# A change to a kernel

A Trainium2 kernel in Tile. Each change is traced through the code before it is run; then its result is given, and at the end why.

## The inputs

From the reference program:

~~~python
D_MODEL = 1024
BATCH = 1
SEQ = 1024
DEPTH = 2
GRID_W = 64
CTX_LEN = 256
HEAD_DIM = 64
SWA_HEADS = 6
SWA_KV_HEADS = 2
WINDOW = 128
GLB_HEADS = 6
GLB_KV_HEADS = 2
MLA_HEADS = 4
MLA_NOPE_DIM = 64
MLA_ROPE_DIM = 32
MLA_V_DIM = 64
MLA_Q_RANK = 256
MLA_KV_RANK = 128
MIX_WIDTH = (SWA_HEADS + GLB_HEADS) * HEAD_DIM + MLA_HEADS * MLA_V_DIM
BLOCK = 128
ROPE_THETA = 10000.0
N_EXPERTS = 16
N_GROUPS = 4
EXPERTS_PER_GROUP = N_EXPERTS // N_GROUPS
TOPK_GROUPS = 1
GROUP_SCORE_TOPK = 2
TOP_K = 2
D_EXPERT = 512
D_SHARED = 512
MOE_BLOCK = 128
EPS = 1e-6
NEG_INF = -1e30
IN_SPLIT_SIZES = (SWA_HEADS * HEAD_DIM, SWA_KV_HEADS * HEAD_DIM, SWA_KV_HEADS * HEAD_DIM,
                  GLB_HEADS * HEAD_DIM, GLB_KV_HEADS * HEAD_DIM, GLB_KV_HEADS * HEAD_DIM,
                  MLA_Q_RANK, MLA_KV_RANK, MLA_ROPE_DIM)
IN_WIDTH = sum(IN_SPLIT_SIZES)
IN_SPLIT_POINTS = tuple(int(p) for p in np.cumsum(IN_SPLIT_SIZES)[:-1])
_drawn_inputs = setup_inputs
def setup_inputs(seed: int = 0) -> dict:
    key = jax.random.key(seed)
    ks = jax.random.split(key, 26)
    L, D, E = DEPTH, D_MODEL, N_EXPERTS
    def nrm(k, shape, s):
        return jax.random.normal(k, shape, jnp.float32) * s
    return {
        "x": nrm(ks[0], (BATCH, SEQ, D), 1.0),
        "c": nrm(ks[1], (BATCH, D), 1.0),
        "ctx": nrm(ks[2], (BATCH, CTX_LEN, D), 1.0),
        "c_ctx": nrm(ks[3], (D,), 1.0),
        "w_mod": nrm(ks[4], (L, D, 6 * D), 0.5 * D ** -0.5),
        "b_mod": nrm(ks[5], (L, 6 * D), 0.02),
        "norm_mix_g": 1.0 + nrm(ks[6], (L, D), 0.1),
        "norm_ffn_g": 1.0 + nrm(ks[7], (L, D), 0.1),
        "w_in": nrm(ks[8], (L, D, IN_WIDTH), D ** -0.5),
        "w_out": nrm(ks[9], (L, MIX_WIDTH, D), MIX_WIDTH ** -0.5),
        "swa_sink": nrm(ks[10], (L, SWA_HEADS), 0.5),
        "glb_q_gain": 1.0 + nrm(ks[11], (L, HEAD_DIM), 0.1),
        "glb_k_gain": 1.0 + nrm(ks[12], (L, HEAD_DIM), 0.1),
        "mla_q_gain": 1.0 + nrm(ks[13], (L, MLA_Q_RANK), 0.1),
        "mla_w_uq": nrm(ks[14], (L, MLA_Q_RANK, MLA_HEADS * (MLA_NOPE_DIM + MLA_ROPE_DIM)), MLA_Q_RANK ** -0.5),
        "mla_kv_gain": 1.0 + nrm(ks[15], (L, MLA_KV_RANK), 0.1),
        "mla_w_ukv": nrm(ks[16], (L, MLA_KV_RANK, MLA_HEADS * (MLA_NOPE_DIM + MLA_V_DIM)), MLA_KV_RANK ** -0.5),
        "router_w": nrm(ks[17], (D, E), D ** -0.5),
        "router_bias": nrm(ks[18], (E,), 0.01),
        "exp_w_gate": nrm(ks[19], (L, E, D, D_EXPERT), D ** -0.5),
        "exp_w_up": nrm(ks[20], (L, E, D, D_EXPERT), D ** -0.5),
        "exp_w_down": nrm(ks[21], (L, E, D_EXPERT, D), D_EXPERT ** -0.5),
        "shr_w_gate": nrm(ks[22], (L, D, D_SHARED), D ** -0.5),
        "shr_w_up": nrm(ks[23], (L, D, D_SHARED), D ** -0.5),
        "shr_w_down": nrm(ks[24], (L, D_SHARED, D), D_SHARED ** -0.5),
        "final_norm_g": 1.0 + nrm(ks[25], (D,), 0.1),
    }
def setup_inputs(seed=0):
    import zlib
    import numpy as np
    out = dict(_drawn_inputs(seed))
    spreads = {}
    factors = {'swa_sink': 8.0, 'glb_q_gain': 5.028, 'glb_k_gain': 6.778, 'mla_q_gain': 4.125}
    for name, (base, spread) in spreads.items():
        noise = np.random.default_rng([zlib.crc32(name.encode()), seed]).standard_normal(out[name].shape)
        drawn = base * np.exp(spread * noise) if base else spread * noise
        out[name] = __import__('jax').numpy.asarray(drawn.astype(out[name].dtype))
    for name, factor in factors.items():
        out[name] = (out[name] * factor).astype(out[name].dtype)
    return out
~~~

## The kernel

This version passes the check below. Parts that the changes do not touch are left out, as marked.

~~~python
from contextlib import ExitStack
import numpy as np
import concourse.bass as bass
import concourse.tile as tile
from concourse import mybir
F32 = mybir.dt.float32
F32R = mybir.dt.float32r
BF16 = mybir.dt.bfloat16
I32 = mybir.dt.int32
AF = mybir.ActivationFunctionType
OP = mybir.AluOpType
AX = mybir.AxisListType
ET = mybir.EngineType
PSUM = bass.MemoryType.PSUM
DRAM = bass.MemoryType.DRAM
P = 128
D = 1024
KD = D // P
DEPTH = 2
NB = 10
NCB = 2
T = NB * P
CTX = NCB * P
E = 16
CAP = 256
OVF = 18
NSLOT = E * CAP + OVF * P
IN_W = 1696
GRP = ((0, 448), (448, 896), (896, 1280), (1280, 1696))
EPS = 1e-6
# ... lines 31 to 36 stand in the diff
for _n, _w in _CONST:
    COFF[_n] = (_o, _o + _w)
    _o += _w
CW = _o
def host_consts():
    c = {}
    i = np.arange(128)
    c["ident"] = np.eye(128)
    c["tri"] = (i[:, None] < i[None, :]) * 1.0
    sel = np.zeros((128, 2))
    for j in range(4):
        sel[32 * j, 0] = 1.0
        sel[32 * j + 1, 1] = 1.0
    c["sel"] = sel
    m = np.zeros((128, 3, 128))
    m[:, 0] = np.where(i[None, :] >= i[:, None], 0.0, NEG)
    m[:, 2] = np.where(i[None, :] <= i[:, None], 0.0, NEG)
    c["mask"] = np.concatenate([np.zeros((128, CTX)), m.reshape(128, 384)], axis=1)
    c["tok"] = i[:, None] + 128.0 * np.arange(NB)[None, :]
    c["iota"] = np.tile(np.arange(E), (128, 1))
    c["key16"] = np.tile(E - np.arange(E), (128, 1))
    c["key4"] = np.tile(4 - np.arange(4), (128, 1))
    c["lev"] = np.tile(128.0 * np.arange(8), (128, 1))
    c["blk"] = np.tile(np.arange(OVF), (128, 1))
    t = np.arange(1024).reshape(8, 128).T
    for d in (64, 32):
# ... lines 63 to 74 left out
class Net:
    def __init__(self, tc, I, out, dbg=None):
        self.tc, self.nc, self.I, self.out, self.dbg = tc, tc.nc, I, out, dbg or {}
        self.es = ExitStack()
    def pool(self, es, name, bufs=1, space=None):
        kw = {} if space is None else {"space": space}
        if space is None or space == PSUM:
            kw["reuse_waits"] = "tile"
        return es.enter_context(self.tc.tile_pool(name=name, bufs=bufs, **kw))
    def t(self, pool, tag, shape, dt=F32, bufs=None):
        kw = {} if bufs is None else {"bufs": bufs}
        return pool.tile(list(shape), dt, name=tag, tag=tag, **kw)
    def split(self, hi, lo, src):
        self.nc.scalar.copy(hi, src)
        self.nc.vector.tensor_tensor(lo, src, hi.bitcast(F32), op=OP.subtract)
    def mm3(self, ps, ah, al, bh, bl, start, stop):
        mm = self.nc.tensor.matmul
        mm(ps, ah, bh, start=start, stop=False)
        mm(ps, ah, bl, start=False, stop=False)
        mm(ps, al, bh, start=False, stop=stop)
    def rinv(self, pool, ss, n, w=1, tag="ri"):
        nc = self.nc
        ms = self.t(pool, tag + "m", [P, w])
        nc.vector.tensor_scalar(ms[:], ss, 1.0 / n, EPS, op0=OP.mult, op1=OP.add)
        r = self.t(pool, tag, [P, w])
        nc.gpsimd.tensor_tensor(r[:], ms[:], self.mhalf[:, 0:1].to_broadcast([P, w]), op=OP.pow)
        return r
    def const(self, pool, first, last):
        a, b = COFF[first][0], COFF[last][1]
        t = self.t(pool, "c_" + first, [P, b - a])
        self.nc.sync.dma_start(t[:], self.I["consts"][:, a:b])
# ... lines 106 to 109 left out
    def setup(self):
        nc, I = self.nc, self.I
        es = self.es
        self.cp = self.pool(es, "consts")
        self.dr = self.pool(es, "scratch", space=DRAM)
        cp = self.cp
        self.c = {}
        self.const(cp, "ident", "ident")
        tes = ExitStack()
        tp = self.pool(tes, "once")
        c2 = self.const(tp, "tri", "sel")
        self.ident = self.c["ident"]
# ... lines 122 to 133 left out
        craw = self.t(tp, "craw", [P, 2, KD])
        nc.scalar.dma_start(craw[:, 0], I["c"].rearrange("o (k p) -> p (o k)", p=P))
        nc.scalar.dma_start(craw[:, 1], I["c_ctx"].rearrange("(k p) -> p k", p=P))
# ... lines 137 to 139 left out
        rraw = self.t(tp, "rraw", [P, KD, E])
        nc.scalar.dma_start(rraw[:], I["router_w"].rearrange("(k p) e -> p k e", p=P))
        self.split(self.rw[:, :, 0:E], self.rw[:, :, E:2 * E], rraw[:])
        tes.close()
        self.rb = self.t(cp, "rb", [P, E])
        nc.scalar.dma_start(self.rb[:], I["router_bias"].partition_broadcast(P))
        self.mod = [[self.dr.tile([2, D], F32, name=f"mod{l}_{s}", tag=f"mod{l}_{s}") for s in range(6)]
                    for l in range(DEPTH)]
        d = lambda n, s, dt=F32: self.dr.tile(s, dt, name=n, tag=n)
        self.ys = d("ys", [NSLOT, D])
        self.h2 = d("h2", [T, D])
        self.S = []
        for l in range(DEPTH):
            self.S.append(dict(
                q=d(f"q{l}", [2, 6, P, T]), k=d(f"k{l}", [2, 2, P, T]),
                v=d(f"v{l}", [8, P, NB, P]), mq=d(f"mq{l}", [2, 4, 96, T]), mk=d(f"mk{l}", [2, 4, 96, T]),
                x=[d(f"x{l}_{b}", [P, D], F32) for b in range(NB)],
                h2=self.h2, xs=[d(f"xs{l}_{b}", [P, D], F32) for b in range(NB)],
                ys=self.ys, tok=d(f"tok{l}", [NSLOT, 1], F32)))
    def mods(self, pool, ps, l, c0, W, bufs=2, q=None):
        for f in self.mod_steps(pool, ps, l, c0, W, bufs, q):
            f()
    def mod_steps(self, pool, ps, l, c0, W, bufs, q):
        nc, I = self.nc, self.I
        q = q or nc.scalar
        st = {}
        def load():
            w = st["w"] = self.t(pool, "wmod", [P, KD, W], bufs=bufs)
            src = I["w_mod"][l, :, c0:c0 + W].rearrange("(k p) n -> p k n", p=P)
            nc.sync.dma_start(w[:, 0:4], src[:, 0:4])
            nc.sync.dma_start(w[:, 4:8], src[:, 4:8])
        def first():
            m = st["m"] = ps(self, "m1", [P, 512])
            for k in range(KD):
                j = 32 * (k % 4)
                nc.tensor.matmul(m[j:j + 32, 0:W], self.scT[:, k, :], st["w"][:, k, :], start=(k < 4), stop=(k >= 4))
        def parts():
            hl = st["hl"] = self.t(pool, "mhl", [P, 2, W], F32R, bufs=1)
            self.split(hl[:, 0], hl[:, 1], st["m"][:, 0:W])
        def fold():
            m2 = st["m2"] = ps(self, "m2", [P, 512])
            hl = st["hl"]
            nc.tensor.matmul(m2[0:2, 0:W], self.sel[:], hl[:, 0], start=True, stop=False)
            nc.tensor.matmul(m2[0:2, 0:W], self.sel[:], hl[:, 1], start=False, stop=True)
        def rows():
            row = self.t(pool, "mrow", [2, 3, W], bufs=1)
            q.dma_start(row[:, 0], I["b_mod"][l, c0:c0 + W].partition_broadcast(2))
            seg, at = divmod(c0, D)
            if seg in (1, 4):
                g = I["norm_mix_g" if seg == 1 else "norm_ffn_g"][l, at:at + W]
                q.dma_start(row[:, 2], g.partition_broadcast(2))
            nc.vector.tensor_tensor(row[:, 1], st["m2"][0:2, 0:W], row[:, 0], op=OP.add)
            if seg in (1, 4):
                nc.vector.scalar_tensor_tensor(row[:, 1], row[:, 1], 1.0, row[:, 2], op0=OP.add, op1=OP.mult)
            q.dma_start(self.mod[l][seg][:, at:at + W], row[:, 1])
        return [load, first, parts, fold, rows]
    def mrow(self, pool, tag, l, seg, s, bufs=1):
        t = self.t(pool, tag, [P, D], bufs=bufs)
        self.nc.scalar.dma_start(t[:], self.mod[l][seg][s, :].partition_broadcast(P))
        return t
    def norm_mod(self, pool, x, A, B, bufs=1):
        nc = self.nc
        junk = self.t(pool, "h", [P, D], bufs=bufs)
        ss = self.t(pool, "ss", [P, 1], bufs=2)
        nc.scalar.activation(junk[:], x, AF.Square, accum_out=ss[:])
        r = self.rinv(pool, ss[:], D)
        nc.vector.scalar_tensor_tensor(junk[:], x, r[:], A, op0=OP.mult, op1=OP.mult)
        nc.vector.tensor_tensor(junk[:], junk[:], B, op=OP.add)
        return junk
    def transp8(self, hT, h, ps):
        nc = self.nc
        for g in range(2):
            tp = ps(self, "tp", [P, 4, P])
            for j in range(4):
                k = 4 * g + j
                nc.tensor.transpose(tp[:, j], h[:, k * P:(k + 1) * P], self.ident)
            self.split(hT[:, 0, 4 * g:4 * g + 4], hT[:, 1, 4 * g:4 * g + 4], tp[:])
    def combine(self, pool, l, b, gate, tag="h", bufs=2):
        nc, S = self.nc, self.S[l]
        x = self.t(pool, "x", [P, D], bufs=bufs - 1)
        nc.sync.dma_start(x[:], S["xs"][b])
        y = []
        for j in range(2):
            y.append(self.t(pool, tag, [P, D], bufs=bufs))
            nc.gpsimd.indirect_dma_start(
                out=y[j][:], out_offset=None, in_=S["ys"][:, :],
# ... lines 226 to 228 left out
        nc.vector.scalar_tensor_tensor(a[:], a[:], self.wts[:, b, 1:2], y[0][:], op0=OP.mult, op1=OP.add)
        nc.vector.tensor_tensor(a[:], a[:], gate, op=OP.mult)
        nc.vector.tensor_tensor(x[:], x[:], a[:], op=OP.add)
# ... lines 232 to 242 left out
        nc.vector.tensor_tensor(out, src, cb, op=OP.mult)
        nc.vector.tensor_tensor(out, out, tmp, op=OP.add)
    def qkv(self, l):
        nc, I, tc = self.nc, self.I, self.tc
        S = self.S[l]
        es = ExitStack()
        with es:
            wp = self.pool(es, "qkvw")
# ... lines 251 to 260 left out
            rp = self.pool(es, "qkvr")
            hp = self.pool(es, "qkvh")
            wh, wl = {}, {}
            for g, (a, b) in enumerate(GRP):
                for kh in range(2):
                    w = b - a
                    raw = self.t(rp, "raw", [P, 4, 448], bufs=2)
# ... lines 268 to 273 left out
            raw = self.t(rp, "raw", [P, 4, 448], bufs=2)
# ... lines 275 to 277 left out
            raw = self.t(rp, "raw", [P, 4, 448], bufs=2)
            raw = raw[:].rearrange("p a b -> p (a b)")[:, 0:512]
# ... lines 280 to 299 left out
            def front(b):
# ... lines 301 to 307 left out
                if l == 0:
                    x = self.t(hp, "x", [P, D], bufs=1)
                    src = I["x"][0, (b - NCB) * P:(b - NCB + 1) * P] if lat else I["ctx"][0, b * P:(b + 1) * P]
# ... lines 311 to 316 left out
            def trans(h):
                hT = self.t(hp, "hT", [P, 2, KD, P], F32R, bufs=2)
                self.transp8(hT, h, ps)
                return hT
            hT = trans(front(0))
            for b in range(NB):
# ... lines 323 to 325 left out
                if b + 1 < NB:
                    hT = trans(h)
# ... lines 328 to 341 left out
    def block_qkv(self, hp, ps, l, b, pg, uq, ukv, gq, gm, gt, tables):
        nc, S = self.nc, self.S[l]
# ... lines 344 to 406 left out
        tp = ps(self, "aux", [P, 4, P])
# ... lines 408 to 431 left out
        def pairs(name, srcs):
            n = len(srcs)
            HT = self.t(hp, "sT", [P, 2, 4, P], F32R, bufs=2)
            tp = ps(self, "aux", [P, 4, P])
# ... lines 436 to 449 left out
        for name, M in (("mq", MQ), ("mk", MK)):
# ... lines 451 to 453 left out
            tp = ps(self, "aux", [P, 4, P])
# ... lines 455 to 459 left out
    def attention(self, l, yT, extra):
        nc, I = self.nc, self.I
        S = self.S[l]
        es = ExitStack()
        with es:
# ... lines 465 to 486 left out
            with self.tc.manual_schedule(engines={ET.PE, ET.Activation, ET.DVE, ET.Pool}):
                todo = []
                lag = []
                for n in range(len(units) + 3):
# ... lines 491 to 499 left out
                    for i in range(parts):
                        if i == min(LAG, parts - 1) and n >= 1:
                            left = todo[done:]
                            todo = left + lag
# ... lines 504 to 512 left out
                    todo = todo[done:]
# ... lines 514 to 548 left out
    def load_head(self, ap, l, h, old):
        nc, S = self.nc, self.S[l]
        L = dict(old) if old else {}
        if h < 12:
            g = h // 6
            kv = (h % 6) // 3
            if h % 3 == 0:
# ... lines 556 to 560 left out
                V = self.t(ap, "V", [P, NB, P], F32R, bufs=2)
# ... lines 562 to 569 left out
        else:
# ... lines 571 to 577 left out
            V = self.t(ap, "V", [P, NB, P], F32R, bufs=2)
# ... lines 579 to 581 left out
    def softmax(self, ap, pp, l, h, qb, L, Pd, sk):
# ... lines 583 to 596 left out
        def score(dst, a, b):
            mm = nc.tensor.matmul
            if mla:
                self.mm3(dst, Q[0:96, 0, qs], Q[0:96, 1, qs], K[0:96, 0, a:b], K[0:96, 1, a:b], True, True)
            else:
                mm(dst, Q[:, 0, qs], K[:, 0, a:b], start=True, stop=False)
                mm(dst, Q[0:64, 0, qs], K[0:64, 1, a:b], start=False, stop=True)
        w = CTX + nl
        def swa_score():
# ... lines 606 to 615 left out
            if qb == NCB:
# ... lines 617 to 620 left out
            for i, (a, b, m) in enumerate(mk):
                nc.vector.tensor_tensor_reduce(sm[:, a:b], pl[:, a:b], mask[:, m:m + b - a], -1.0, init,
                                               OP.add, OP.min, st[:, i:i + 1])
# ... lines 624 to 660 left out
        def norm():
            st, p = d["st"], d["p"]
            tot = st[:, 4:5]
            if nl and not swa:
                tot = st[:, 10:11]
                nc.gpsimd.tensor_tensor(tot, st[:, 4:5], st[:, 5:6], op=OP.add)
            nc.vector.reciprocal(st[:, 11:12], tot)
            nc.gpsimd.tensor_tensor(p[:, 0:w], p[:, 0:w], st[:, 11:12].to_broadcast([P, w]), op=OP.mult)
        return {"sl": sl, "sc": sc, "mx": mx, "exp": exp, "norm": norm}
    def pv(self, ap, pp, yT, h, r, L, Pd):
        nc = self.nc
        V = L["V"]
        q0, q1 = r
        nq = q1 - q0
        lat = q0 >= NCB
        swa = h < 6
        tiles = [(kb, q0, q1) for kb in range(NCB)]
        if lat:
            for kb in range(NCB, NB):
# ... lines 680 to 683 left out
                if a < b:
                    tiles.append((kb, a, b))
        st = {}
        def trans(i):
            kb, a, b = tiles[i]
            tp = st["tp", i] = self.t(pp, "tp", [P, 4, P], bufs=2)
            for qb in range(a, b):
                p, k0 = Pd[qb]
                c = kb * P if kb < NCB else CTX + kb * P - k0
                nc.tensor.transpose(tp[:, qb - a], p[:, c:c + P], self.ident)
        def split(i):
            kb, a, b = tiles[i]
            pt = st[i] = self.t(ap, "pt", [P, 2, 4, P], F32R, bufs=4)
            n = b - a
            self.split(pt[:, 0, 0:n], pt[:, 1, 0:n], st["tp", i][:, 0:n])
        def prod(i):
# ... lines 700 to 709 left out
            if i == len(tiles) - 1:
# ... lines 711 to 715 left out
                nc.gpsimd.tensor_tensor(yT[z:z + 64, h // 2, q0 * P:q1 * P], yt[:, 0, 0:w], yt[:, 1, 0:w], op=OP.add)
        def pv(i):
            self.prods.append(lambda: prod(i))
            if len(self.prods) > 2:
                self.prods.pop(0)()
        return [dict(t=lambda i=i: trans(i), split=lambda i=i: split(i), pv=lambda i=i: pv(i))
                for i in range(len(tiles))]
    def wout(self, l, yT):
        nc, I = self.nc, self.I
        S = self.S[l]
        last = l == DEPTH - 1
        es = ExitStack()
        with es:
            wp = self.pool(es, "wo")
            pp = self.pool(es, "wop", space=PSUM)
            rp = self.pool(es, "wor")
            PSB = {"tp": 2, "o": 2, "lg": 2}
            ps = lambda s, tag, shape: s.t(pp, tag, shape, bufs=PSB[tag])
            w = {}
            for k in range(4):
                raw = self.t(rp, "raw", [P, 2, D], bufs=3)
                nc.sync.dma_start(raw[:], I["w_out"][l, k * 256:(k + 1) * 256].rearrange("(k p) n -> p k n", p=P))
                w[k] = self.t(wp, f"wo{k}", [P, 2, 2, D], F32R)
                self.split(w[k][:, 0], w[k][:, 1], raw[:])
            for b in range(NCB if last else 0, NB):
                lat = b >= NCB
                s = 0 if lat else 1
                if b in (0, NCB):
                    gate = self.mrow(wp, "gate", l, 2, s)
                    A = self.mrow(wp, "A", l, 4, s)
                    B = self.mrow(wp, "B", l, 3, s)
                x = self.t(rp, "x", [P, D], bufs=2)
                if l == 0:
                    src = I["x"][0, (b - NCB) * P:(b - NCB + 1) * P] if lat else I["ctx"][0, b * P:(b + 1) * P]
                else:
                    src = S["x"][b]
                nc.scalar.dma_start(x[:], src)
                yh = self.t(rp, "yh", [P, 2, KD, P], F32R, bufs=2)
                self.split(yh[:, 0], yh[:, 1], yT[:, :, b * P:(b + 1) * P])
                g = self.t(rp, "g", [P, D], bufs=1)
                for n in range(2):
                    o = ps(self, "o", [P, 512])
                    c = slice(n * 512, (n + 1) * 512)
# ... lines 759 to 761 left out
                    nc.vector.tensor_tensor(g[:, c], o[:], gate[:, c], op=OP.mult)
                nc.gpsimd.tensor_tensor(x[:], x[:], g[:], op=OP.add)
                nc.sync.dma_start(S["x"][b], x[:])
                h = self.norm_mod(rp, x[:], A[:], B[:], bufs=2)
                nc.sync.dma_start(S["h2"][b * P:(b + 1) * P, :], h[:])
                hT = self.t(rp, "hT", [P, 2, KD, P], F32R, bufs=2)
                self.transp8(hT, h, ps)
                lg = ps(self, "lg", [P, 2 * E])
                for k in range(KD):
                    nc.tensor.matmul(lg[:], hT[:, 0, k], self.rw[:, k], start=(k == 0), stop=False)
                    nc.tensor.matmul(lg[:, 0:E], hT[:, 1, k], self.rw[:, k, 0:E], start=False, stop=(k == KD - 1))
                t16 = self.t(rp, "t16", [P, 2, E], bufs=2)
                nc.scalar.copy(t16[:, 0], lg[:, E:2 * E])
                nc.vector.tensor_tensor(t16[:, 1], lg[:, 0:E], t16[:, 0], op=OP.add)
                nc.scalar.activation(self.sc[:, b], t16[:, 1], AF.Sigmoid)
            if last:
                nc.vector.memset(self.sc[:, 0:NCB], 0.5)
    def route(self, l, rt, ps):
        nc = self.nc
        S = self.S[l]
        V, G = nc.vector, nc.gpsimd
        b0 = NCB if l == DEPTH - 1 else 0
        nb = NB - b0
        self.const(rt, "tok", "blk")
        c = self.c
        sc = self.sc[:, b0:NB]
        T3 = lambda tag, *s: self.t(rt, tag, [P, *s])
        tt, ts = V.tensor_tensor, V.tensor_scalar
        red = lambda o, i, op: V.tensor_reduce(o, i, axis=AX.X, op=op)
# ... lines 791 to 803 stand in the diff
            red(m[:], v, OP.max)
            tt(o, v, bc(m, n), op=OP.is_equal)
            tt(o, o, row(key, n), op=OP.mult)
            red(m[:], o, OP.max)
            tt(o, o, bc(m, n), op=OP.is_equal)
        g1 = T3("g1", nb, 4)
        first_max(g1[:], gs[:], c["key4"], 4)
        gb = g1[:].rearrange("p b (g o) -> p b g o", o=1).to_broadcast([P, nb, 4, 4])
        mb = T3("mb", nb, E)
        mb4 = mb[:].rearrange("p b (g i) -> p b g i", i=4)
        tt(mb4, bi[:].rearrange("p b (g i) -> p b g i", i=4), gb, op=OP.mult)
        pen = T3("pen", nb, 4)
        ts(pen[:], g1[:], 1.0, 1e30, op0=OP.subtract, op1=OP.mult)
        tt(mb4, mb4, pen[:].rearrange("p b (g o) -> p b g o", o=1).to_broadcast([P, nb, 4, 4]), op=OP.add)
        oh = [T3(f"oh{j}", nb, E) for j in range(2)]
        first_max(oh[0][:], mb[:], c["key16"], E)
        V.scalar_tensor_tensor(mb[:], oh[0][:], -3e30, mb[:], op0=OP.mult, op1=OP.add)
        first_max(oh[1][:], mb[:], c["key16"], E)
        tmp = T3("tmp", nb, E)
        w = [T3(f"w{j}", nb) for j in range(2)]
        for j in range(2):
            tt(tmp[:], sc, oh[j][:], op=OP.mult)
            red(w[j][:], tmp[:], OP.add)
        tt(m[:], w[0][:], w[1][:], op=OP.add)
        V.reciprocal(m[:], m[:])
        for j in range(2):
# ... lines 830 to 835 stand in the diff
        nc.tensor.matmul(p2[:], self.oneb[:], A[:], start=True, stop=True)
        rk = T3("rk", nb, E)
        V.tensor_copy(rk[:], p1[:])
        cum = T3("cum", nb + 1, E)
        V.memset(cum[:, 0], 0.0)
        for b in range(nb):
            tt(cum[:, b + 1], p2[:, b], cum[:, b], op=OP.add)
        tt(rk[:], rk[:], cum[:, 0:nb], op=OP.add)
        cnt = cum[:, nb]
        ov = T3("ov", E)
        ts(ov[:], cnt, float(CAP), None, op0=OP.subtract)
        lv = T3("lv", E, 8)
        tt(lv[:], ov[:, :, None].to_broadcast([P, E, 8]),
           c["lev"].rearrange("p (o j) -> p o j", o=1).to_broadcast([P, E, 8]), op=OP.is_gt)
        nbk = T3("nbk", 2, E)
        red(nbk[:, 0], lv[:], OP.add)
        cur = nbk[:, 0]
        nx = T3("pf", 4, E)
        for i, s in enumerate((1, 2, 4, 8)):
            V.tensor_copy(nx[:, i, 0:s], cur[:, 0:s])
            tt(nx[:, i, s:], cur[:, s:], cur[:, 0:E - s], op=OP.add)
            cur = nx[:, i]
# ... lines 858 to 868 stand in the diff
        fl = T3("fl", E)
        ts(fl[:], cnt, float(P), None, op0=OP.is_gt)
        self.flag = self.t(self.rtp, "flag", [P, E + 1], I32)
        V.tensor_copy(self.flag[:, 0:E], fl[:])
        V.tensor_copy(self.flag[:, E:E + 1], end[:, E - 1:E])
        q = [T3(f"q{j}", nb) for j in range(6)]
        sf = T3("sf", nb, 2)
        for j in range(2):
            for src, dst in ((rk[:], q[0]), (row(c["iota"], E), q[1]), (row(base[:], E), q[2])):
                tt(tmp[:], oh[j][:], src, op=OP.mult)
                red(dst[:], tmp[:], OP.add)
            ts(q[3][:], q[0][:], float(CAP), None, op0=OP.is_ge)
            ts(q[4][:], q[1][:], float(CAP), None, op0=OP.mult)
            tt(q[5][:], q[4][:], q[0][:], op=OP.add)
            ts(q[2][:], q[2][:], float(P), float(E * CAP - CAP), op0=OP.mult, op1=OP.add)
            tt(q[2][:], q[2][:], q[4][:], op=OP.subtract)
            tt(q[2][:], q[2][:], q[3][:], op=OP.mult)
# ... lines 886 to 892 stand in the diff
            for j in range(2):
# ... lines 894 to 908 stand in the diff
                nc.sync.dma_start(r[:, m], src[m][i * 256:(i + 1) * 256, :].rearrange("(k p) n -> p k n", p=P))
# ... lines 910 to 927 stand in the diff
    def act(self, hp, g):
        a = self.t(hp, "a", [P, 512], bufs=2)
        self.nc.scalar.activation(a[:], g[0][:], AF.Silu)
        self.nc.vector.tensor_tensor(a[:], g[1][:], a[:], op=OP.mult)
        return a
    def actT(self, hp, ps, a):
        tp = ps(self, "tp", [P, 4, P])
        for k in range(4):
            self.nc.tensor.transpose(tp[:, k], a[:, k * P:(k + 1) * P], self.ident)
        aT = self.t(hp, "aT", [P, 2, 4, P], F32R, bufs=2)
        self.split(aT[:, 0], aT[:, 1], tp[:])
        return aT
    def y_out(self, hp, o, dst):
# ... lines 941 to 947 stand in the diff
        last = l == DEPTH - 1
        b0 = NCB if last else 0
        es = ExitStack()
# ... lines 951 to 1048 stand in the diff
        ge = self.t(hp, "ovg", [P, 1], I32, bufs=1)
        nc.vector.tensor_copy(ge[:], self.gidx[:, ds(i + 2 * E, 1)])
# ... lines 1051 to 1064 stand in the diff
        es = ExitStack()
        with es:
            fp = self.pool(es, "fin")
            gate = self.mrow(fp, "gate", DEPTH - 1, 5, 0)
            fg = self.t(fp, "fg", [P, D])
            nc.scalar.dma_start(fg[:], I["final_norm_g"].partition_broadcast(P))
            for b in range(NCB, NB):
                x = self.combine(fp, DEPTH - 1, b, gate[:], "y", 4)
                o = self.t(fp, "o", [P, D], bufs=2)
                ss = self.t(fp, "ss", [P, 1], bufs=2)
                nc.scalar.activation(o[:], x[:], AF.Square, accum_out=ss[:])
                r = self.rinv(fp, ss[:], D)
                nc.vector.scalar_tensor_tensor(o[:], x[:], r[:], fg[:], op0=OP.mult, op1=OP.mult)
                nc.scalar.dma_start(self.out[0, (b - NCB) * P:(b - NCB + 1) * P, :], o[:])
    def run(self, upto=99):
        with self.es:
            self.setup()
            self.rtp = self.pool(self.es, "rtp")
            self.sc = self.t(self.rtp, "sc", [P, NB, E])
            self.wts = self.t(self.rtp, "wts", [P, NB, 2])
            self.slot = self.t(self.rtp, "slot", [P, NB, 2], I32)
            n = 0
            for l in range(DEPTH):
                self.qkv(l)
                n += 1
                if n >= upto:
                    return
                yes = ExitStack()
                with yes:
# ... lines 1094 to 1096 left out
                    def extra(es, pp, l=l):
                        if l:
                            return []
                        mp = self.pool(es, "modw")
                        psm = lambda s, tag, shape: s.t(pp, "tp", shape, bufs=2)
                        todo = [(0, i) for i in range(8, 24)] + [(1, i) for i in range(24)]
                        return [self.mod_steps(mp, psm, l, i * 256, 256, 1, nc.sync) for l, i in todo]
# ... lines 1104 to 1116 left out
_INS = ["x", "c", "ctx", "c_ctx", "w_mod", "b_mod", "norm_mix_g", "norm_ffn_g", "w_in", "w_out", "swa_sink",
        "glb_q_gain", "glb_k_gain", "mla_q_gain", "mla_w_uq", "mla_kv_gain", "mla_w_ukv", "router_w", "router_bias",
        "exp_w_gate", "exp_w_up", "exp_w_down", "shr_w_gate", "shr_w_up", "shr_w_down", "final_norm_g"]
def kernel(**inputs):
# ... lines 1121 to 1123 left out
    arrays, I = {}, {}
    for name in _INS + ["consts"]:
        a = host_consts() if name == "consts" else np.ascontiguousarray(inputs[name])
        arrays[f"in_{name}_dram"] = a
        I[name] = nc.dram_tensor(f"in_{name}_dram", a.shape, mybir.dt.from_np(a.dtype), kind="ExternalInput").ap()
    out = nc.dram_tensor("out_0_dram", (1, 1024, D), F32, kind="ExternalOutput").ap()
    with tile.TileContext(nc) as tc:
        Net(tc, I, out).run()
    r = run_bass_kernel_spmd(nc, [arrays], core_ids=[0])
    return r.results[0]["out_0_dram"]
~~~

## The check

Each version is built for the chip and then run in the instruction-level simulator with its race detector on. The run must end, and the outputs must be finite and agree with the reference within bounds. A version can fail by a data race, a semaphore race, a deadlock, NaN or inf, wrong values, a read of memory that it has not written, or a refusal by the build. The simulator fills memory that was never written with NaN and refuses most reads of bytes that still belong to an earlier tile. Tile gives a tile its slot at its first write; tiles of one tag take their slots in the order in which the code first writes them, while other ready work may be reordered; a deadlock over slots is found when the kernel is built. The race detector takes semaphore waits and drains, with what follows from them, as order. Queue order serves between TensorE's matmuls and transposes, except in the row-tile case below; on another engine it does not order a compute instruction's write after an earlier compute instruction's read, whatever the distance. It also counts as data races, when nothing orders them, two engines on one PSUM bank and 32-partition quadrant, reads included; two matmuls from different row tiles of one tiling mode into one bank and quadrant; and two Pool instructions in which different Q7 cores both read or both write the same 16 partitions, the cores being counted from each operand's start partition. A wait on an engine's compute instruction covers its earlier compute instructions. Most reads of SBUF or PSUM bytes last written under another tensor's name are refused, padding included.

## Change 1, to the kernel above

~~~diff
--- before.py
+++ after.py
@@ -31,6 +31,8 @@
 NEG = -1e30
 MLA_SCALE = 96.0 ** -0.5
 PBUF = 10
+RING = 8
+RAWS = 2
 _CONST = (("ident", 128), ("c64", 512), ("s64", 512), ("c32", 256), ("s32", 256), ("mask", 640),
           ("tok", NB), ("iota", E), ("key16", E), ("key4", 4), ("lev", 8), ("blk", OVF), ("tri", 128), ("sel", 2))
 COFF, _o = {}, 0
@@ -791,13 +793,13 @@
         row = lambda ap, n: ap.rearrange("p (o e) -> p o e", o=1).to_broadcast([P, nb, n])
         bi = T3("bi", nb, E)
         tt(bi[:], sc, row(self.rb[:], E), op=OP.add)
-        pr = T3("pr", nb * 4, 6)
+        pr = T3("pr", OVF * E)[:, 0:nb * 24].rearrange("p (b j) -> p b j", j=6)
         b4 = bi[:].rearrange("p b (g i) -> p (b g) i", i=4)
         tt(pr[:, :, 0:3], b4[:, :, 0:3], b4[:, :, 1:4], op=OP.add)
         tt(pr[:, :, 3:5], b4[:, :, 0:2], b4[:, :, 2:4], op=OP.add)
         tt(pr[:, :, 5:6], b4[:, :, 0:1], b4[:, :, 3:4], op=OP.add)
         gs = T3("gs", nb, 4)
-        red(gs[:].rearrange("p b g -> p (b g)"), pr[:], OP.max)
+        red(gs[:].rearrange("p b g -> p (b g)"), pr, OP.max)
         m = T3("m", nb)
         bc = lambda a, n: a[:, :, None].to_broadcast([P, nb, n])
         def first_max(o, v, key, n):
@@ -830,6 +832,7 @@
             tt(self.wts[:, b0:NB, j], w[j][:], m[:], op=OP.mult)
         A = self.t(rt, "A", [P, nb, E], BF16)
         tt(A[:], oh[0][:], oh[1][:], op=OP.add)
+        yield
         p1 = ps(self, "tp", [P, nb, E])
         nc.tensor.matmul(p1[:], self.trib[:], A[:], start=True, stop=True)
         p2 = ps(self, "tp", [P, nb, E])
@@ -858,11 +861,11 @@
         end = cur
         base = T3("base", E)
         tt(base[:], end, nbk[:, 0], op=OP.subtract)
-        ob = T3("ob", OVF, E)
-        tt(ob[:], end.rearrange("p (o e) -> p o e", o=1).to_broadcast([P, OVF, E]),
+        ob = T3("pr", OVF * E)[:].rearrange("p (b e) -> p b e", e=E)
+        tt(ob, end.rearrange("p (o e) -> p o e", o=1).to_broadcast([P, OVF, E]),
            c["blk"][:, :, None].to_broadcast([P, OVF, E]), op=OP.is_le)
         oe = T3("oe", OVF)
-        red(oe[:], ob[:], OP.add)
+        red(oe[:], ob, OP.add)
         ts(oe[:], oe[:], float(E - 1), None, op0=OP.min)
         self.oei = self.t(self.rtp, "oei", [P, OVF], I32)
         V.tensor_copy(self.oei[:], oe[:])
@@ -886,7 +889,7 @@
             tt(sf[:, :, j], q[5][:], q[2][:], op=OP.add)
         V.tensor_copy(self.slot[:, b0:NB], sf[:])
         nt = NSLOT // P
-        z = self.t(rt, "z", [nt, P])
+        z = self.t(rt, "zr", [nt, P])
         V.memset(z[:], float(b0 * P))
         nc.sync.dma_start(S["tok"][:, :].rearrange("(c p) o -> c (p o)", p=P), z[:])
         for b in range(b0, NB):
@@ -894,15 +897,17 @@
                 G.indirect_dma_start(
                     out=S["tok"][:, :], out_offset=bass.IndirectOffsetOnAxis(ap=self.slot[:, b, j:j + 1], axis=0),
                     in_=c["tok"][:, b:b + 1], in_offset=None)
+        yield
         zr = self.t(rt, "zr", [nt, P])
         nc.sync.dma_start(zr[:], S["tok"][:, :].rearrange("(c p) o -> c (p o)", p=P))
         pt = ps(self, "tp", [P, 4, P])
         nc.tensor.transpose(pt[:, 0, 0:nt], zr[:], self.ident[0:nt, 0:nt])
         self.gidx = self.t(self.rtp, "gidx", [P, nt], I32)
         V.tensor_copy(self.gidx[:], pt[:, 0, 0:nt])
-    def load_piece(self, wp, rp, kind, i, src, raw_bufs=2, ring=7):
+        yield
+    def load_raw(self, rp, kind, i, src):
         nc = self.nc
-        raw = self.t(rp, "raw", [P, 2048], bufs=raw_bufs)
+        raw = self.t(rp, "raw", [P, 2048], bufs=RAWS)
         if kind == "gu":
             r = raw[:].rearrange("p (m k n) -> p m k n", m=2, k=2)
             for m in range(2):
@@ -910,18 +915,21 @@
         else:
             r = raw[:].rearrange("p (k n) -> p k n", k=4)
             nc.sync.dma_start(r, src[2][:, i * 512:(i + 1) * 512].rearrange("(k p) n -> p k n", p=P))
-        w = self.t(wp, "w", [P, 2, 2048], F32R, bufs=ring)
+        return raw
+    def load_piece(self, wp, rp, kind, i, src):
+        raw = self.load_raw(rp, kind, i, src)
+        w = self.t(wp, "w", [P, 2, 2048], F32R, bufs=RING)
         self.split(w[:, 0], w[:, 1], raw[:])
         return w
-    def gu_mm(self, g, hT, w):
-        for kp in range(4):
+    def gu_mm(self, g, hT, w, kps=range(4)):
+        for kp in kps:
             for m in range(2):
                 for k2 in range(2):
                     k = 2 * kp + k2
                     c = slice((2 * m + k2) * 512, (2 * m + k2 + 1) * 512)
                     self.mm3(g[m][:], hT[:, 0, k], hT[:, 1, k], w[kp][:, 0, c], w[kp][:, 1, c], k == 0, k == KD - 1)
-    def d_mm(self, o, aT, w):
-        for n in range(2):
+    def d_mm(self, o, aT, w, ns=range(2)):
+        for n in ns:
             for k in range(4):
                 c = slice(k * 512, (k + 1) * 512)
                 self.mm3(o[n][:], aT[:, 0, k], aT[:, 1, k], w[n][:, 0, c], w[n][:, 1, c], k == 0, k == 3)
@@ -941,7 +949,7 @@
         y = self.t(hp, "y", [P, D], bufs=2)
         self.nc.scalar.copy(y[:, 0:512], o[0][:])
         self.nc.vector.tensor_copy(y[:, 512:1024], o[1][:])
-        self.nc.sync.dma_start(dst, y[:])
+        self.nc.gpsimd.dma_start(dst, y[:])
     def moe(self, l):
         nc, I, tc = self.nc, self.I, self.tc
         S = self.S[l]
@@ -951,98 +959,198 @@
         with es:
             pp = self.pool(es, "moep", space=PSUM)
             hp = self.pool(es, "moeh")
-            rt = self.pool(es, "route")
             wp = self.pool(es, "moew")
             rp = self.pool(es, "moer")
             PSB = {"tp": 2, "g": 2, "u": 2, "o": 2}
             ps = lambda s, tag, shape: s.t(pp, tag, shape, bufs=PSB[tag])
             two = lambda: (ps(self, "g", [P, 512]), ps(self, "u", [P, 512]))
             outp = lambda: (ps(self, "o", [P, 512]), ps(self, "o", [P, 512]))
-            def hidden(src=None, idx=None):
+            def fetch(src=None, idx=None):
                 hr = self.t(hp, "hr", [P, D], bufs=2)
                 if idx is None:
-                    nc.scalar.dma_start(hr[:], src)
+                    nc.sync.dma_start(hr[:], src)
                 else:
                     nc.gpsimd.indirect_dma_start(out=hr[:], out_offset=None, in_=S["h2"][:, :],
                                                  in_offset=bass.IndirectOffsetOnAxis(ap=idx, axis=0))
+                return hr
+            def hidden(hr):
                 hT = self.t(hp, "hT", [P, 2, KD, P], F32R, bufs=2)
-                self.transp8(hT, hr, ps)
+                def half(g):
+                    tp = ps(self, "tp", [P, 4, P])
+                    for j in range(4):
+                        k = 4 * g + j
+                        nc.tensor.transpose(tp[:, j], hr[:, k * P:(k + 1) * P], self.ident)
+                    self.split(hT[:, 0, 4 * g:4 * g + 4], hT[:, 1, 4 * g:4 * g + 4], tp[:])
+                return hT, half
+            def both(hr):
+                hT, half = hidden(hr)
+                half(0)
+                half(1)
                 return hT
-            src = (I["shr_w_gate"][l], I["shr_w_up"][l], I["shr_w_down"][l])
-            wg = [self.load_piece(wp, rp, "gu", i, src) for i in range(4)]
-            wd = [self.load_piece(wp, rp, "d", i, src) for i in range(2)]
-            for b in range(b0, NB):
-                hT = hidden(S["h2"][b * P:(b + 1) * P, :])
-                g = two()
-                self.gu_mm(g, hT, wg)
-                aT = self.actT(hp, ps, self.act(hp, g))
-                o = outp()
-                self.d_mm(o, aT, wd)
+            shr = (I["shr_w_gate"][l], I["shr_w_up"][l], I["shr_w_down"][l])
+            srcs = [(I["exp_w_gate"][l, e], I["exp_w_up"][l, e], I["exp_w_down"][l, e]) for e in range(E)]
+            order = [("gu", -1, i) for i in range(4)] + [("d", -1, i) for i in range(2)]
+            order += [("gu", 0, i) for i in range(4)]
+            for e in range(1, E + 1):
+                if e < E:
+                    order += [("gu", e, i) for i in range(4)]
+                order += [("d", e - 1, i) for i in range(2)]
+            W = {}
+            todo = list(order)
+            free = [RING]
+            def piece(n=1):
+                for _ in range(n):
+                    if todo and free[0]:
+                        free[0] -= 1
+                        kind, e, i = todo.pop(0)
+                        W[kind, e, i] = self.load_piece(wp, rp, kind, i, shr if e < 0 else srcs[e])
+            gus = lambda e: [W["gu", e, i] for i in range(4)]
+            ds_ = lambda e: [W["d", e, i] for i in range(2)]
+            rt_es = ExitStack()
+            rt = self.pool(rt_es, "route")
+            gate = {}
+            def gates(b):
                 if b in (b0, NCB):
-                    gate = self.mrow(hp, "gate", l, 5, 0 if b >= NCB else 1)
-                x = self.t(hp, "y", [P, D], bufs=2)
-                nc.scalar.dma_start(x[:], S["x"][b])
-                for n in range(2):
-                    z = self.t(hp, "a", [P, 512], bufs=2)
-                    c = slice(n * 512, n * 512 + 512)
-                    nc.vector.tensor_tensor(z[:], o[n][:], gate[:, c], op=OP.mult)
-                    nc.gpsimd.tensor_tensor(x[:, c], x[:, c], z[:], op=OP.add)
-                nc.sync.dma_start(S["xs"][b], x[:])
-                if b == b0:
-                    self.route(l, rt, ps)
-            srcs = [(I["exp_w_gate"][l, e], I["exp_w_up"][l, e], I["exp_w_down"][l, e]) for e in range(E)]
-            ctx = {}
-            def gather(e):
-                ctx[e] = {"hT": [hidden(idx=self.gidx[:, 2 * e + i:2 * e + i + 1]) for i in range(2)]}
-            def skip(o, lhs, rhs):
-                for t in o:
-                    nc.tensor.matmul(t[:], lhs, rhs, start=True, stop=True)
-            def down(e, i):
-                c = ctx[e]
-                aT = self.actT(hp, ps, c["a"][i])
-                return aT
-            vals = {}
-            gather(0)
-            for e in range(E + 1):
-                if e < E:
-                    vals[e] = nc.values_load(self.flag[0:1, e:e + 1], engines=[ET.PE], min_val=0, max_val=1,
-                                             skip_runtime_bounds_check_because="a comparison's result")
-                    c = ctx[e]
-                    c["wg"] = [self.load_piece(wp, rp, "gu", i, srcs[e]) for i in range(4)]
-                    g = two()
-                    self.gu_mm(g, c["hT"][0], c["wg"])
-                    c["a"] = [self.act(hp, g)]
-                if e:
-                    d = ctx[e - 1]
-                    d["wd"] = [self.load_piece(wp, rp, "d", i, srcs[e - 1]) for i in range(2)]
-                    aT = self.actT(hp, ps, d["a"][0])
-                    o = outp()
-                    self.d_mm(o, aT, d["wd"])
-                    self.y_out(hp, o, S["ys"][2 * (e - 1) * P:(2 * e - 1) * P, :])
-                if e < E:
-                    g = two()
-                    for arm in tc.Switch({ET.PE: vals[e]}, 2):
-                        if arm:
-                            self.gu_mm(g, c["hT"][1], c["wg"])
-                        else:
-                            skip(g, c["hT"][1][:, 0, 0], c["wg"][0][:, 0, 0:512])
-                    c["a"].append(self.act(hp, g))
-                    if e + 1 < E:
-                        gather(e + 1)
-                if e:
-                    aT = self.actT(hp, ps, d["a"][1])
-                    o = outp()
-                    for arm in tc.Switch({ET.PE: vals[e - 1]}, 2):
-                        if arm:
-                            self.d_mm(o, aT, d["wd"])
-                        else:
-                            skip(o, aT[:, 0, 0], d["wd"][0][:, 0, 0:512])
-                    self.y_out(hp, o, S["ys"][(2 * e - 1) * P:2 * e * P, :])
+                    g = self.t(rt, "gate", [P, D])
+                    nc.sync.dma_start(g[:], self.mod[l][5][0 if b >= NCB else 1, :].partition_broadcast(P))
+                    gate[0] = g
+            def sh_out(b, o, n):
+                c = slice(n * 512, n * 512 + 512)
+                if n == 0:
+                    gate["x"] = self.t(hp, "y", [P, D], bufs=2)
+                    nc.sync.dma_start(gate["x"][:], S["x"][b])
+                    gates(b)
+                x = gate["x"]
+                z = self.t(rt, "z5", [P, 512], bufs=1)
+                nc.vector.tensor_tensor(z[:], o[n][:], gate[0][:, c], op=OP.mult)
+                nc.gpsimd.tensor_tensor(x[:, c], x[:, c], z[:], op=OP.add)
+                if n == 1:
+                    nc.gpsimd.dma_start(S["xs"][b], x[:])
+            with tc.manual_schedule(engines={ET.PE, ET.Activation, ET.DVE, ET.Pool}):
+                routing = self.route(l, rt, ps)
+                blocks = list(range(b0, NB))
+                hr = {b0: fetch(S["h2"][b0 * P:(b0 + 1) * P, :])}
+                hT = {b0: both(hr[b0])}
+                next(routing)
+                piece(4)
+                a = {}
+                for b in blocks + [NB]:
+                    if b < NB:
+                        if b + 1 < NB:
+                            hr[b + 1] = fetch(S["h2"][(b + 1) * P:(b + 2) * P, :])
+                        g = two()
+                        self.gu_mm(g, hT[b], gus(-1), range(0, 2))
+                    if b == b0:
+                        piece(2)
+                    if b > b0:
+                        aT = self.actT(hp, ps, a[b - 1])
+                    if b < NB:
+                        self.gu_mm(g, hT[b], gus(-1), range(2, 4))
+                        a[b] = self.act(hp, g)
+                        if b > b0 and b < b0 + 4:
+                            piece()
+                        if b == NB - 1:
+                            free[0] += 4
+                            piece(2)
+                    if b + 1 < NB:
+                        hT[b + 1], half = hidden(hr[b + 1])
+                        half(0)
+                    if b > b0:
+                        o = outp()
+                        self.d_mm(o, aT, ds_(-1), [0])
+                        sh_out(b - 1, o, 0)
+                    if b + 1 < NB:
+                        half(1)
+                    if b > b0:
+                        self.d_mm(o, aT, ds_(-1), [1])
+                        sh_out(b - 1, o, 1)
+                    if b == NB:
+                        free[0] += 2
+                    if b in (b0 + 1, b0 + 5):
+                        next(routing)
+                    if b == NB - 1:
+                        hr = [fetch(idx=self.gidx[:, i:i + 1]) for i in range(2)]
+                rt_es.close()
+                self.routed(l, hp, ps, two, outp, fetch, hidden, both, hr, piece, free, W, gus, ds_)
             nov = nc.values_load(self.flag[0:1, E:E + 1], min_val=0, max_val=OVF,
                                  skip_runtime_bounds_check_because="bounded by the number of assignments")
             with tc.For_i(0, nov, 1) as i:
-                self.overflow(l, hp, ps, wp, rp, i, hidden, two, outp)
-    def overflow(self, l, hp, ps, wp, rp, i, hidden, two, outp):
+                self.overflow(l, hp, ps, wp, rp, i, fetch, both, two, outp)
+    def routed(self, l, hp, ps, two, outp, fetch, hidden, both, hr, piece, free, W, gus, ds_):
+        nc, tc = self.nc, self.tc
+        S = self.S[l]
+        def skip(o, lhs, rhs):
+            for t in o:
+                nc.tensor.matmul(t[:], lhs, rhs, start=True, stop=True)
+        hT = {(0, i): both(hr[i]) for i in range(2)}
+        while (("gu", 0, 3) not in W):
+            piece(1)
+        a, vals = {}, {}
+        for e in range(E + 1):
+            more = e + 1 < E
+            if e < E:
+                vals[e] = nc.values_load(self.flag[0:1, e:e + 1], engines=[ET.PE], min_val=0, max_val=1,
+                                         skip_runtime_bounds_check_because="a comparison's result")
+            if more:
+                hr = [fetch(idx=self.gidx[:, 2 * e + 2 + i:2 * e + 3 + i]) for i in range(2)]
+            if e < E:
+                w = gus(e)
+                g = two()
+                self.gu_mm(g, hT[e, 0], w, [0])
+                if more:
+                    piece(2)
+                self.gu_mm(g, hT[e, 0], w, [1])
+            aT = []
+            if e:
+                aT.append(self.actT(hp, ps, a[e - 1, 0]))
+            if e < E:
+                self.gu_mm(g, hT[e, 0], w, [2])
+            if e:
+                aT.append(self.actT(hp, ps, a[e - 1, 1]))
+            if e < E:
+                self.gu_mm(g, hT[e, 0], w, [3])
+                if more:
+                    piece(1)
+                a[e, 0] = self.act(hp, g)
+                g = two()
+                for arm in tc.Switch({ET.PE: vals[e]}, 2):
+                    if arm:
+                        self.gu_mm(g, hT[e, 1], w)
+                    else:
+                        skip(g, hT[e, 1][:, 0, 0], w[0][:, 0, 0:512])
+                free[0] += 4
+                a[e, 1] = self.act(hp, g)
+                piece(1)
+            if more:
+                hT[e + 1, 0], half = hidden(hr[0])
+                half(0)
+            if e:
+                d = ds_(e - 1)
+                o = outp()
+                self.d_mm(o, aT[0], d, [0])
+            if more:
+                half(1)
+            if e:
+                self.d_mm(o, aT[0], d, [1])
+                piece(1)
+                self.y_out(hp, o, S["ys"][2 * (e - 1) * P:(2 * e - 1) * P, :])
+            if more:
+                hT[e + 1, 1], half = hidden(hr[1])
+                half(0)
+            if e:
+                o = outp()
+                for arm in tc.Switch({ET.PE: vals[e - 1]}, 2):
+                    if arm:
+                        self.d_mm(o, aT[1], d)
+                    else:
+                        skip(o, aT[1][:, 0, 0], d[0][:, 0, 0:512])
+                free[0] += 2
+            piece(2)
+            if more:
+                half(1)
+            if e:
+                self.y_out(hp, o, S["ys"][(2 * e - 1) * P:2 * e * P, :])
+    def overflow(self, l, hp, ps, wp, rp, i, fetch, both, two, outp):
         nc, I = self.nc, self.I
         S = self.S[l]
         ds = bass.ds
@@ -1051,14 +1159,16 @@
         e = nc.values_load(self.oei[0:1, ds(i, 1)], engines=[ET.SP], min_val=0, max_val=E - 1,
                            skip_runtime_bounds_check_because="clamped")
         src = tuple(I[n][l, ds(e, 1)].rearrange("o k n -> (o k) n") for n in ("exp_w_gate", "exp_w_up", "exp_w_down"))
-        hT = hidden(idx=ge[:])
-        wg = [self.load_piece(wp, rp, "gu", j, src) for j in range(4)]
+        hT = both(fetch(idx=ge[:]))
         g = two()
-        self.gu_mm(g, hT, wg)
-        wd = [self.load_piece(wp, rp, "d", j, src) for j in range(2)]
+        for j in range(4):
+            w = self.load_piece(wp, rp, "gu", j, src)
+            self.gu_mm(g, hT, {j: w}, [j])
         aT = self.actT(hp, ps, self.act(hp, g))
         o = outp()
-        self.d_mm(o, aT, wd)
+        for j in range(2):
+            w = self.load_piece(wp, rp, "d", j, src)
+            self.d_mm(o, aT, {j: w}, [j])
         self.y_out(hp, o, S["ys"][ds(i * P + E * CAP, P), :])
     def final(self):
         nc, I = self.nc, self.I
~~~

### Trace

**1. The hunks in order.**
- Constants `RING = 8`, `RAWS = 2`. The `w` ring goes from 7 to 8 slots.
- `pr` becomes a slice of a [P, 288] tile, and `ob` takes the same tag `pr`.
- `route` gains three `yield` lines, and `z` takes tag `zr`.
- `load_piece` splits into `load_raw` plus the split. `gu_mm` and `d_mm` take index lists.
- `y_out` stores on the gpsimd queue.
- `moe`: `rt` is opened last and closed early. `gate` and `z5` live in `rt`. Pieces are counted by `free`. Everything down to the end of `routed` runs inside `manual_schedule`.
- `overflow` loads one piece and uses it at once.

**2. Tag `pr`.** `nb*24` is 240 for layer 0 and 192 for layer 1, both within 288. The view has 40 or 32 rows of 6. The three `tt` lines write columns 0:3, 3:5 and 5:6, so `red` reads only written bytes. The second tile writes all 18 x 16 = 288 elements before `red(oe[:], ob, ...)`. The first `pr` has its last reader in `gs`, long before that. The tag has one slot, and nothing holds it across the reuse.

**3. Tag `zr`.** `nt` = (4096 + 2304)/128 = 50. `z` has one reader, the DMA into `S["tok"]`. The new `zr` is filled by a DMA that reads `S["tok"]` after the 20 (or 16) scatters. The reuse follows a dependency that already exists through the DRAM tile.

**4. The generator.** `next(routing)` is called before the loop, at b0+1 and at b0+5, which makes three calls for three yields. The final `yield` keeps the third from raising StopIteration. Part 1 makes `A`, part 2 makes `flag`, `slot` and the scatters, and part 3 makes `gidx`. The first `gidx` reader is at b = 9. Part 3 runs at b = 5 in layer 0 and b = 7 in layer 1, so both precede it. `flag` is read in `routed`, later still.

**5. Ring, by hand.** Does any piece get used before it is made, or made with no slot?
- Start: free 8. `piece(4)` makes gu(-1)0..3, free 4. At b0, `piece(2)` makes d(-1), free 2. At b0+1 and b0+2, gu(0)0 and 1, free 0. At b0+3 nothing.
- b = 9: gu(-1) has had its last `gu_mm`, free 4, then gu(0)2 and 3, free 2. b = 10: after the last shared `d_mm`, free 4.
- e = 0: 2 + 1 pieces of gu(1), free 1. After the Switch free 5, gu(1)3, free 4. The final `piece(2)` makes d(0), free 2.
- e = 1: gu(2)0 and 1, free 0. `piece(1)` does nothing. +4, gu(2)2, free 3. After the d products gu(2)3, free 2. +2, then d(1), free 2. This is the steady state.
- e = 15: +4, d(15)0, then d(15)1 after the first tile's products. e = 16 uses d(15).

Every `W` key exists when it is read. Releases occur in the order gu(e), d(e-1), which is also the order of making, so even a strictly rotating ring would find its slot. Piece 14, d(0)0, would take piece 6's slot, gu(0)0, whose readers end at the Switch of e = 0. Every +4 and +2 stands after the last reader in code.

**6. Other tags under fixed engine order.** In straight code, a cycle needs a first write placed before, or in the same instruction as, the last access to the slot's holder.
- `hT`, 2: the write of b+1 follows all of `gu_mm` b. hT[e+1,0] follows the Switch on hT[e,1].
- `hr`, 2: both gathers for e+1 stand after the last `half(1)` of trip e-1.
- `a`, 2: both transposes of a[e-1,*] precede `act` for a[e,0].
- `aT`, 2: the products of the previous trip are earlier.
- `g`/`u`, 2 each: each pair is read by `act` before the pair after next is written.
- `o`, 2: the first `y_out` precedes the Switch that writes the next pair.
- `tp`, 2: p1 and p2 are allocated when previous `tp` tiles have their splits in code.
- `z5` and `gate`, 1: in layer 0 the second gate load sits in `sh_out(2, o, 0)`, after the multiplies for b = 1.

No tag closes a cycle.

**7. PSUM.** 2+2+2+2 = 8 banks. Splitting `gu_mm` leaves groups in g and u open while transposes go to `tp`. Per the Trainium skill's PSUM page, `first_mm` clears only its own bank and quadrants, so the open groups keep their bits. `start` comes only at k == 0, in piece 0. In overflow `{j: w}` with `[j]` keeps that.

**8. Space, in bytes.** Taking 32-byte padding:
- `w` 8 x 16384 = 131072; `raw` 16384.
- `moeh`: hr 8192, hT 16384, a 4096, aT 8192, y 8192, ovg 32 = 45088.
- `route`: const 288, bi 640, pr 1152, gs/g1/pen 480, mb 640, oh 1280, tmp 640, A 320, rk 640, cum 704, lv 512, pf 256, q 384, zr 512, gate 4096, z5 2048, small ones 704 = 15296.
- `rtp` about 1248; `consts` about 3200, partly from unseen lines.

The total is about 212288. The SBUF page gives about 208 KiB usable, about 212,800 bytes, so about 500 bytes stay. Without the two shared tags (960 + 512) it would be 213760, over the limit. The sum is tight and the constants' part is an estimate, so it is not proven.

**9. Moved DMAs.** `y_out` and the `xs` store now use the Pool queue. They are plain fp32 copies from SBUF to DRAM, legal there. `ys` gathers and `xs` loads later go through tracked DRAM tiles. In overflow the destination offset uses `i`, a loop value for which `nov` is loaded with no engine list, whereas `e` is for SP and its users are `nc.sync` loads in `load_raw`. That pairing holds.

**10. Pool and Vector sharing.** In `sh_out` DVE writes `z`, Pool reads it, and one slot forces the next DVE write to wait on Pool through Tile's semaphores. The Pool operands all start at partition 0, so the Q7 cores keep their own partitions.

**11. Switch within `manual_schedule`.** The arms contain only PE matmuls, and the values are loaded for PE. Both arms write the full g, u or o banks, so `act` and `y_out` read written data in the skip case. Whether the builder takes a Switch in a manual schedule is not settled by the printed lines.

**12. Pool lifetimes.** `rt` is opened last and closed first. `gidx`, `flag` and `oei` live in `rtp`. Nothing in `routed` or `overflow` reads `rt`.

**13. Weighing.** No race, missing write or slot cycle was found. The riskiest new access is the ring refill across shared and expert pieces, closed by `free[0] += 4` and `free[0] += 2` standing after the last readers. What remains is the narrow space sum and the Switch under manual order. The forecast is a pass.

Verdict before the run: it passes the check (chance of passing: 75 in 100).

### Result

The version passed the check.

## Why change 1 passed

A near version deadlocked:

~~~text
DeadlockException: Deadlock detected!
Tile raw_12307 (needed by I-12308, InstDMACopy from kernel.py::914) is waiting for a slot of tag 'raw' (without tag= or offset=, a tile's tag is its name) of pool 'moer' (bufs=2); all of that tag's slots are held by raw_11466, raw_12276.
Tile w_11469 (needed by I-11470, InstTensorCopy from kernel.py::90) is waiting for a slot of tag 'w' (without tag= or offset=, a tile's tag is its name) of pool 'moew' (bufs=8); all of that tag's slots are held by w_10920, w_10926, w_10932, w_10938, w_10971, w_10976, w_11084, w_11350.
[cut]
~~~

From that version to this one (the hunks that bear on the fault; one other is left out):

~~~diff
--- before.py
+++ after.py
@@ -998,7 +998,9 @@
             W = {}
             todo = list(order)
+            free = [RING]
             def piece(n=1):
                 for _ in range(n):
-                    if todo:
+                    if todo and free[0]:
+                        free[0] -= 1
                         kind, e, i = todo.pop(0)
                         W[kind, e, i] = self.load_piece(wp, rp, kind, i, shr if e < 0 else srcs[e])
@@ -1045,7 +1047,10 @@
                     if b < NB:
                         self.gu_mm(g, hT[b], gus(-1), range(2, 4))
+                        a[b] = self.act(hp, g)
                         if b > b0 and b < b0 + 4:
                             piece()
-                        a[b] = self.act(hp, g)
+                        if b == NB - 1:
+                            free[0] += 4
+                            piece(2)
                     if b + 1 < NB:
                         hT[b + 1], half = hidden(hr[b + 1])
@@ -1060,4 +1065,6 @@
                         self.d_mm(o, aT, ds_(-1), [1])
                         sh_out(b - 1, o, 1)
+                    if b == NB:
+                        free[0] += 2
                     if b in (b0 + 1, b0 + 5):
                         next(routing)
@@ -1077,5 +1084,6 @@
                 nc.tensor.matmul(t[:], lhs, rhs, start=True, stop=True)
         hT = {(0, i): both(hr[i]) for i in range(2)}
-        piece(1)
+        while (("gu", 0, 3) not in W):
+            piece(1)
         a, vals = {}, {}
         for e in range(E + 1):
@@ -1111,4 +1119,5 @@
                     else:
                         skip(g, hT[e, 1][:, 0, 0], w[0][:, 0, 0:512])
+                free[0] += 4
                 a[e, 1] = self.act(hp, g)
                 piece(1)
@@ -1136,5 +1145,6 @@
                     else:
                         skip(o, aT[1][:, 0, 0], d[0][:, 0, 0:512])
-            piece(1)
+                free[0] += 2
+            piece(2)
             if more:
                 half(1)
~~~

The `w` ring is most exposed in the shared phase. Six shared pieces and two of gu(0) fill all eight slots by b0+2. The next call, at b0+3, would make a ninth. Its slot can only come from gu(-1), which the PE still reads at b = 9. `if todo and free[0]:` turns that call into nothing. `free[0] += 4` stands after the last `gu_mm`, before `piece(2)`.

The near version tested only `if todo:`, so the ninth piece was made at b0+3, before `a[b] = self.act(hp, g)`. Under `manual_schedule` its split sits on ACT ahead of that `act`. The split waits for PE products of later blocks, and those wait for `act` to free the g/u banks. The message fits: w_11469, wanted by I-11470 from `split`, is the ninth, behind exactly eight holders (four, two, one and one by their ids). raw_11466 is likely its own staging tile. With raw_12276 it fills `raw`, so raw_12307 also waits.

The rule comes from the message: all slots of the tag are held. Fixed engine order, from the code, closes the cycle.

On a chip. No chip run of this version is shown, and a pass in the simulator leaves that open.

The trace in hindsight. Step 5 decided it. Its counts recheck: free 8, 4, 2, 0 through b0+2, nothing at b0+3, then 2 after gu(0)3, 4 after the shared products, and 2 at the end of e = 0 and of e = 1. Step 6 supports it for the other tags. The sum in step 8 recounts to 212288, with about 500 left under about 212,800, but its `consts` share rested on left-out lines. The pass settles that the space suffices, and that the builder takes a Switch inside `manual_schedule`, the doubt of step 11. Running the ring without the `free` test would have shown the ninth piece at b0+3; the trace did not try that.

To carry over. When weight loads are moved ahead under a fixed engine order, count live pieces against the ring at every load call. Check that each split stands, on its own engine, behind everything that the last reader of the slot it needs depends on.
